# A change to a kernel

A Trainium2 kernel in raw Bass. Each change is traced through the code before it is run; then its result is given, and at the end why.

## The inputs

From the reference program:

~~~python
D_MODEL = 1024
BATCH = 1
SEQ = 2048
DEPTH = 1
DEC_BATCH = 8
DEC_SEQ = 1
PAST_LEN = 4096
PAGE_SIZE = 128
GLA_HEADS = 4
GLA_DV = D_MODEL // 2 // GLA_HEADS
GLA_DK = GLA_DV // 2
GLA_WIDTH = GLA_HEADS * GLA_DV
GLA_KWIDTH = GLA_HEADS * GLA_DK
GLA_RANK = 16
GLA_TAU = 16.0
GLA_CHUNK = 64
SWA_HEADS = 8
SWA_HD = 64
SWA_KV_HEADS = 2
SWA_GROUP = SWA_HEADS // SWA_KV_HEADS
SWA_WIDTH = SWA_HEADS * SWA_HD
SWA_KVWIDTH = SWA_KV_HEADS * SWA_HD
WINDOW = 128
MIX_WIDTH = GLA_WIDTH + SWA_WIDTH
EPS = 1e-6
NEG_INF = -1e30
SPLITS = (GLA_KWIDTH, GLA_KWIDTH, GLA_WIDTH, GLA_WIDTH, GLA_RANK,
          SWA_WIDTH, SWA_KVWIDTH, SWA_KVWIDTH, SWA_WIDTH)
IN_WIDTH = sum(SPLITS)
SPLIT_POINTS = [int(o) for o in np.cumsum(SPLITS)[:-1]]
kernel_name = "hymba_gla_swa_sink_step"
_drawn_inputs = setup_inputs
def setup_inputs(seed: int = 0) -> dict:
    key = jax.random.key(seed)
    ks = jax.random.split(key, 16)
    w_buf = min(WINDOW, PAST_LEN)
    f32 = jnp.float32
    return {
        "x_prompt": jax.random.normal(ks[0], (BATCH, SEQ, D_MODEL), f32),
        "x_sample": jax.random.normal(ks[1], (DEC_BATCH, DEC_SEQ, D_MODEL), f32),
        "state_gla": 0.5 * jax.random.normal(ks[2], (DEPTH, DEC_BATCH, GLA_HEADS, GLA_DK, GLA_DV), f32),
        "cache_win_k": jax.random.normal(ks[3], (DEPTH, DEC_BATCH, w_buf, SWA_KV_HEADS, SWA_HD), f32),
        "cache_win_v": jax.random.normal(ks[4], (DEPTH, DEC_BATCH, w_buf, SWA_KV_HEADS, SWA_HD), f32),
        "norm_in": 1.0 + 0.01 * jax.random.normal(ks[5], (DEPTH, D_MODEL), f32),
        "w_in": jax.random.normal(ks[6], (DEPTH, D_MODEL, IN_WIDTH), f32) * D_MODEL ** -0.5,
        "w_gate_up": jax.random.normal(ks[7], (DEPTH, GLA_RANK, GLA_KWIDTH), f32) * GLA_RANK ** -0.5,
        "b_gate": 0.1 * jax.random.normal(ks[8], (DEPTH, GLA_KWIDTH), f32),
        "gla_norm": 1.0 + 0.01 * jax.random.normal(ks[9], (DEPTH, GLA_DV), f32),
        "attn_sinks": 0.5 * jax.random.normal(ks[10], (DEPTH, SWA_HEADS), f32),
        "w_out": jax.random.normal(ks[11], (DEPTH, MIX_WIDTH, D_MODEL), f32) * MIX_WIDTH ** -0.5,
        "norm_f": 1.0 + 0.01 * jax.random.normal(ks[12], (D_MODEL,), f32),
    }
def setup_inputs(seed=0):
    import zlib
    import numpy as np
    out = dict(_drawn_inputs(seed))
    spreads = {}
    factors = {'norm_in': 3.645, 'gla_norm': 40.334, 'attn_sinks': 64.0, 'norm_f': 33.31}
    for name, (base, spread) in spreads.items():
        noise = np.random.default_rng([zlib.crc32(name.encode()), seed]).standard_normal(out[name].shape)
        drawn = base * np.exp(spread * noise) if base else spread * noise
        out[name] = __import__('jax').numpy.asarray(drawn.astype(out[name].dtype))
    for name, factor in factors.items():
        out[name] = (out[name] * factor).astype(out[name].dtype)
    return out
~~~

## The kernel

This version passes the check below. Parts that the changes do not touch are left out, as marked.

~~~python
from contextlib import ExitStack
import concourse.bass as bass
from concourse import mybir
F32 = mybir.dt.float32
F16 = mybir.dt.float16
BF16 = mybir.dt.bfloat16
I32 = mybir.dt.int32
ALU = mybir.AluOpType
ACT = mybir.ActivationFunctionType
AX = mybir.AxisListType
P = 128
D = 1024
# ... lines 13 to 19 left out
FT = HG * DK // P
KVH, GRP, HD = 2, 4, 64
# ... lines 22 to 42 left out
class Tile:
    def __init__(self, off, j=None):
        self.off, self.j = off, j
# ... lines 46 to 52 left out
    def static(self):
        return self.j is None
    @property
    def tokens(self):
        return NS if self.static and self.off == NT else P
    @property
    def sample(self):
        return self.static and self.off == NT
class Events:
    def __init__(self, sem, names):
        self.sem, self.names = sem, names
    def at(self, name, t):
        return t.n * len(self.names) + (self.names.index(name) + 1)
    def wait(self, eng, name, t):
        if not (t.static and t.off < 0):
            eng.wait_ge(self.sem, self.at(name, t))
class Ring:
    def __init__(self, banks, full, freed, order, tail=None, head=None):
        self.banks, self.full, self.freed, self.order = banks, full, freed, order
        self.tail = order if tail is None else tail
        self.head = [(u, n) for n in range(2) for u, _ in order] if head is None else head
# ... lines 74 to 77 left out
    def _in_head(self, t):
        return t.static and t.off < 2
    def bank(self, name, t):
        if self._in_head(t):
            return self.banks[self.head.index((name, t.off)) % 2]
        return self.banks[(len(self.order) * t.p + self._index(name, t)) % 2]
    def wait_full(self, eng, name, t):
        if self._in_head(t):
            eng.wait_ge(self.full, self.head.index((name, t.off)) + 1)
        else:
            eng.wait_ge(self.full, t.n * len(self.order) + (self._index(name, t) + 1))
    def wait_freed(self, eng, name, t):
        who = dict(self._list(t))[name]
        if self._in_head(t):
            before = self.head[:self.head.index((name, t.off)) + 1]
            eng.wait_ge(self.freed[who], sum(1 for u, _ in before if dict(self.order)[u] == who))
            return
        total = sum(1 for _, w in self.order if w == who)
        rank = [u for u, w in self._list(t) if w == who].index(name) + 1
        eng.wait_ge(self.freed[who], t.n * total + rank)
    def wait_free(self, eng, name, t):
        if self._in_head(t):
            i = self.head.index((name, t.off))
            if i >= 2:
                before, n = self.head[i - 2]
# ... lines 103 to 109 left out
def bcast(ap, axis, n):
    ap = ap.unsqueeze(axis)
    shape = list(ap.shape)
    shape[axis] = n
    return ap.broadcast_to(shape)
def hymba_step_kernel(nc, xT_d, xq_d, xsT_d, xs_d, w_d, gin_d, gout_d, wgu_d, bg_d, sink_d, normf_d, normfT_d,
                      state_d, kcT_d, vc_d, sinks_s_d, ident_d, tri_d, lvl_d, leafscan_d, band_d,
                      y_d, ys_d, Sp_d, kp_d, vp_d, Ss_d, ksT_d, vs_d):
    with ExitStack() as ctx:
        def sb(name, shape, dt=F32):
            return ctx.enter_context(nc.sbuf_tensor(name, shape, dt))
        def sem(name):
            return ctx.enter_context(nc.semaphore(name))
# ... lines 123 to 141 left out
        flex = sb("flex", [P, 8192])
        stage = [flex[:, 4096 * s:4096 * s + 4096] for s in range(2)]
        stage += [w[:, :, :].rearrange("p d c -> p (d c)").bitcast(F32) for w in (wo_hi, wo_lo)]
        at = [0]
        def part(n):
            at[0] += n
            return flex[:, at[0] - n:at[0]]
        xres = part(D)
        QE = part(4 * FT * P).rearrange("p (l f h c) -> p l f h c", l=4, f=FT, h=2)
        gates = part(D)
        PT = part(2 * 2 * P).rearrange("p (h k c) -> p h k c", h=2, k=2)
        KST = part(HG * DK)
        at[0] = 4096
        EX = part(8 * FT * P).rearrange("p (s f c) -> p s f c", s=8, f=FT)
        PR = part(2 * 2 * 2 * P).rearrange("p (s h c) -> p s h c", s=2, h=2)
        QL = part(FT * P).rearrange("p (f c) -> p f c", f=FT)
        AT = part(HG * P).rearrange("p (h c) -> p h c", h=HG)
        bsum = part(FT * P).rearrange("p (f c) -> p f c", f=FT)
        assert at[0] <= 8192
        lsum = sb("decay_sum_leaf", [P, FT, P])
        ogT_hi = sb("ogT_hi", [P, DT, P], F16)
        ogT_lo = sb("ogT_lo", [P, DT, P], F16)
# ... lines 164 to 170 stand in the diff
        leafscan = sb("leaf_scan", [P, 2, P])
        diag = sb("rstd_diag", [P, P])
        gin = sb("norm_in", [P, DT])
        gout = sb("gla_norm", [P, DT])
        wgu = sb("w_gate_up", [RANK, HG * DK])
        bg = sb("b_gate", [P, FT])
        sink = sb("sinks", [P, 8])
        nsink = sb("neg_sinks", [P, 8])
        wabs = sb("w_abs", [P, 2, DT])
        wcol = sb("w_col", [P, 4])
        gs = sb("w_scale", [P, 2, DT])
        inv = sb("inv_scale", [P, NG])
        invq = sb("inv_scale_q", [P, 2])
        ones = sb("ones", [P, 1])
        xst = sb("x_stat", [P, 2, 8])
        ost = sb("o_stat", [P, 8, HG])
        hst = sb("h_stat", [P, 8])
        wst = sb("win_stat", [P, 6, 8])
        amax = sb("row_max", [P, 4])
        isc = sb("row_unscale", [P, 2])
# ... lines 191 to 199 left out
        tail_out = sem("tail_out")
        w_row = sem("w_rowmax_done")
        w_max = sem("w_max_done")
        w_scaled = sem("w_scale_done")
        w_dve = sem("w_dve_steps")
        w_hi_done = sem("w_hi_done")
        w_lo_done = sem("w_lo_done")
        w_lo_pool = sem("w_lo_pool")
        w_in_place = sem("w_scaled_in_place")
        w_hi_pool = sem("w_hi_for_pool")
        first_in = sem("first_in")
        ones_set = sem("ones_set")
        init = sem("init_done")
        pj = Ring(banks[0:2], sem("proj_full"), {"act": sem("proj_freed_act"), "dve": sem("proj_freed_dve")},
                  [("bc", "dve"), ("gqk", "act"), ("sq", "act"), ("sklow", "dve"), ("gv", "dve"),
                   ("gg", "act"), ("sg", "act")],
                  [("bc", "dve"), ("gqk", "act"), ("sq", "act"), ("sklow", "dve"), ("gv", "dve"), ("low", "act"),
                   ("gates", "act"), ("z", "dve"), ("kt", "dve"), ("kv0", "dve"), ("kv1", "dve"), ("sc0", "dve"),
                   ("sc1", "dve"), ("kv2", "dve"), ("kv3", "dve"), ("pT", "dve"), ("pv", "dve"), ("o", "dve"),
                   ("ss", "dve"), ("y", "dve"), ("hs", "dve")],
# ... lines 220 to 226 stand in the diff
                  [("glT", "act"), ("z", "dve"), ("pt0", "dve"), ("pt1", "act"), ("pt2", "act"), ("pt3", "act"),
                   ("KST", "act"), ("SU", "dve"), ("og0", "dve"), ("og1", "dve")])
        act_u = Events(sem("act_norm"), ["ssq", "ln", "exp", "hi"])
        dve_u = Events(sem("dve_norm"), ["ms", "n0", "n1", "rstd", "diag", "lo"])
        act_g = Events(sem("act_gla"), ["az", "ez", "l1", "E"])
        dve_g = Events(sem("dve_gla"), ["mz", "la", "lc", "scan", "Q", "QF", "L16"])
# ... lines 233 to 240 stand in the diff
                                        "gsc1", "isc", "hms", "hn0", "hn1", "hr", "y"])
        act_o = Events(sem("act_out"), ["oss", "oln", "oexp", "hi0", "hi1", "hss", "hln", "hexp"])
        kT_in = sem("sample_keys_in")
        v_in = sem("sample_values_in")
        state_in = sem("sample_state_in")
        sx_in = sem("sample_x_in")
        smp = {"act": Events(sem("sample_act"), ["az", "ez", "l1", "a", "exp", "oln", "oexp", "hln", "hexp"]),
               "dve": Events(sem("sample_dve"), [
                   "mz", "km", "qz", "q2", "la", "kT", "qsz", "qs", "mx0", "mx", "nm", "esi", "sum", "den", "rden",
                   "pn", "sq", "n0", "n1", "rstd", "on", "gg", "am", "amc", "rsc", "rscs", "og", "hi", "lo",
                   "isc", "h0", "h1", "hsq", "hsum", "hn0", "hn1", "hr", "hn", "out"]),
               "pool": Events(sem("sample_pool"), ["am"])}
        w_at = [0]
        def wpart(n):
            w_at[0] += n
            return w_region[:, w_at[0] - n:w_at[0]]
        s_state = wpart(NS * FT * DV).rearrange("p (b f c) -> p b f c", b=NS, f=FT)
        s_kT = wpart(NS * P).rearrange("p (b c) -> p b c", b=NS)
        s_v = wpart(NS * P).rearrange("p (b c) -> p b c", b=NS)
        s_km = wpart(NS * HG * DK).rearrange("p (b c) -> p b c", b=NS)[0:NS]
# ... lines 261 to 284 left out
        def head(u, i):
            return (u // 2 * 2 + i) * KVH + u % 2
# ... lines 287 to 306 left out
        def _(sp):
            def load_x(t):
                n = t.tokens
                if not (t.static and t.off < 1):
# ... lines 311 to 316 left out
                if not (t.static and t.off < 1):
# ... lines 318 to 335 left out
            for dst, src in ((gout[:, :], gout_d), (wgu[:, :], wgu_d), (bg[:, :], bg_d), (sink[:, :], sink_d), (normf[:, :], normf_d),
                             (leafmask[:, :], tri_d), (lvlmask[:, :, :], lvl_d), (leafscan[:, :, :], leafscan_d),
                             (band[:, :, :], band_d), (s_sink[:, 0:1], sinks_s_d),
# ... lines 339 to 345 left out
            def body(t):
                n = t.tokens
                if not (t.static and t.off == 0):
                    sp.wait_ge(y_out, t.n * 16)
                sp.dma_start(xres, xq_d[bass.ds(t.n, 1)].rearrange("a p c -> (a p) c")).then_inc(xres_in, 16)
                if not (t.static and t.off + 2 > NT):
# ... lines 352 to 386 left out
        def _(pe):
# ... lines 388 to 413 left out
            def proj(t, name):
                if t.static and t.off <= 1:
# ... lines 416 to 419 left out
                dve_u.wait(pe, "lo", t)
                bank = pj.bank(name, t)
                if name == "gqk":
                    mm = features(t, bank, 0, COL[name], 4)
                elif name == "sq":
                    mm = features(t, bank, 0, COL[name], 4)
                elif name == "gates":
                    mm = features(t, bank, 0, COL["gg"], DT, step=NS)
                elif name == "sklow":
                    features(t, bank, 0, COL[name], 1)
                    mm = rows(t, bank, P, COL[name] + P, P + RANK)
                else:
                    mm = rows(t, bank, 0, COL[name], 512)
                mm.then_inc(pj.full, 1)
            def scores(t, pair):
                units = [f"s{2 * pair + h}" for h in range(KVH)]
                for name in units:
                    at_ring.wait_free(pe, name, t)
                if pair == 0:
                    pj.wait_freed(pe, "sq", t)
# ... lines 440 to 461 stand in the diff
                        c = (2 * i + kb) * P
                        tp = nc.tensor.transpose(bank[:, c:c + P], PR[:, u % 2, i, kb * P:kb * P + P], ident[:, :])
                tp.then_inc(tr.full, 1)
            def values(t, u):
                if u == 0 and not (t.static and t.off == 0):
                    dve_o.wait(pe, "sg", t + -1)
                tr.wait_freed(pe, f"pt{u}", t)
                h = u % 2
                for i in range(2):
                    c = (u // 2 * 2 + i) * P + h * HD
                    for kb in range(2):
                        mm = nc.tensor.matmul(accS[:, c:c + HD], PT[:, i, kb, :],
                                              vwin[:, t.p, kb, h * HD:h * HD + HD], start=kb == 0, stop=kb == 1)
                mm.then_inc(pe_pv.sem, 1)
            def turn_low(t):
                tr.wait_free(pe, "glT", t)
                pj.wait_freed(pe, "sklow", t)
                nc.tensor.transpose(tr.bank("glT", t)[0:RANK, 0:P], glow[:, t.p, :], ident[:, :]).then_inc(tr.full, 1)
            def gate_up(t):
                tr.wait_free(pe, "z", t)
# ... lines 482 to 487 left out
            def leaf_scores(t):
                for h in range(2):
                    at_ring.wait_free(pe, f"leaf{h}", t)
                dve_g.wait(pe, "QF", t)
                for f in range(FT):
                    for h in range(2):
                        r = h * DK
                        mm = nc.tensor.matmul(at_ring.bank(f"leaf{h}", t)[:, f * P:f * P + P],
                                              EX[r:r + DK, S_LEAFK, f, :], QL[r:r + DK, f, :], start=True, stop=True)
                        if f == FT - 1:
                            mm.then_inc(at_ring.full, 1)
            def level_scores(t, name, l0):
                at_ring.wait_free(pe, name, t)
                bank = at_ring.bank(name, t)
                for l in range(2):
                    for f in range(FT):
                        c = (l * FT + f) * P
                        mm = nc.tensor.matmul(bank[:, c:c + P], EX[:, l0 + l, f, :],
                                              QE[:, l0 + l, f].rearrange("p h c -> p (h c)"), start=True, stop=True)
                mm.then_inc(at_ring.full, 1)
            def turn_keys(t):
                tr.wait_free(pe, "KST", t)
                dve_g.wait(pe, "QF", t)
                for f in range(FT):
                    tp = nc.tensor.transpose(tr.bank("KST", t)[:, f * P:f * P + P], EX[:, S_STATE, f, :], ident[:, :])
                tp.then_inc(tr.full, 1)
            def gla_out(t):
                if not (t.static and t.off == 0):
                    dve_o.wait(pe, "gg", t + -1)
                    tr.wait_freed(pe, "SU", t + -1)
                at_ring.wait_freed(pe, "L2", t)
                pj.wait_freed(pe, "gv", t)
                for f in range(FT):
                    nc.tensor.matmul(accG[:, f * 2 * DV:(f + 1) * 2 * DV], EX[:, S_INTER, f, :],
                                     S_bd[:, f].rearrange("p h c -> p (h c)"), start=f == 0, stop=False,
                                     skip_group_check=True)
                for h in range(HG):
                    mm = nc.tensor.matmul(accG[:, h * DV:h * DV + DV], AT[:, h, :],
                                          gv[:, t.p, h * DV:h * DV + DV], start=False, stop=h == HG - 1,
                                          skip_group_check=True)
# ... lines 528 to 537 left out
            def turn_out(t, g):
# ... lines 539 to 543 left out
                for k in range(4):
                    c = (4 * g + k) * P
                    tp = nc.tensor.transpose(bank[:, k * P:k * P + n], gates[0:n, c:c + P], ident[0:n, 0:n])
                tp.then_inc(tr.full, 1)
            def out_proj(t, g):
                n = t.tokens
                name = f"y{g}"
                at_ring.wait_free(pe, name, t)
                if g == 0:
                    tr.wait_freed(pe, "og1", t)
                    if t.static and t.off == 0:
# ... lines 555 to 557 left out
                split_product(at_ring.bank(name, t)[0:n, :],
                              [(ogT_hi[:, f, 0:n], ogT_lo[:, f, 0:n], wo_hi[:, f, c:c + 512], wo_lo[:, f, c:c + 512])
                               for f in range(DT)]).then_inc(at_ring.full, 1)
# ... lines 561 to 564 left out
            def s_turn_low():
                bank = s_begin("low")
                pj.wait_freed(pe, "sklow", S)
                nc.tensor.transpose(bank[0:RANK, 0:NS], glow[0:NS, S.p, :], ident[0:NS, 0:NS]).then_inc(pj.full, 1)
# ... lines 569 to 575 left out
            def s_turn_keys():
                bank = s_begin("kt")
                for f in range(FT):
                    tp = nc.tensor.transpose(bank[0:NS, f * P:f * P + P], gk[:, S.p, f, 0:NS], ident[:, :])
# ... lines 580 to 596 left out
            def s_turn_probs():
                bank = s_begin("pT")
                after(pe, "dve_pn")
                for b in range(NS):
                    tp = nc.tensor.transpose(bank[:, 8 * b:8 * b + 8], s_p[:, b, :], ident[0:8, 0:8])
# ... lines 602 to 634 left out
            for name, n in pj.head[:-4]:
# ... lines 636 to 639 left out
            pe.wait_ge(init, 1)
            def body(t):
                nxt = t + 1
                early = t.static and t.off == 0
                turn_low(t)
                if early:
# ... lines 646 to 652 left out
                if early:
# ... lines 654 to 660 left out
                if not early:
# ... lines 662 to 671 left out
                if not early:
# ... lines 673 to 679 left out
                if not (t.static and t.off + 2 > NT):
# ... lines 681 to 728 left out
        def _(act):
# ... lines 730 to 733 left out
            def norm_rows(t):
# ... lines 735 to 738 left out
                nc.scalar.activation(s[:, 3:4], s[:, 2:3], ACT.Exp, scale=-0.5).then_inc(act_u.sem, 1)
            def split_u(t):
                n = t.tokens
                pj.wait_freed(act, "bc", t)
                if not (t.static and t.off < 2):
                    pj.wait_full(act, "sg", t + -2)
                nc.scalar.copy(u_hi[:, t.p, :, 0:n], xT[:, :, 0:n]).then_inc(act_u.sem, 1)
            def take_qk(t):
# ... lines 747 to 749 left out
                nc.scalar.activation(gq[:, t.p, :, 0:n], bank[:, 0:2, 0:n], ACT.Identity, scale=invq[:, 0:1])
                nc.scalar.activation(gk[:, t.p, :, 0:n], bank[:, 2:4, 0:n], ACT.Identity,
                                     scale=inv[:, 0:1]).then_inc(pj.freed["act"], 1)
            def take_sq(t):
# ... lines 754 to 756 left out
                nc.scalar.activation(sq[:, t.p, :, 0:n], bank[:, :, 0:n], ACT.Identity,
                                     scale=invq[:, 1:2]).then_inc(pj.freed["act"], 1)
            def take_gate(t, g):
                n, name = t.tokens, ("gg", "sg")[g]
                pj.wait_full(act, name, t)
                if g == 0 and not (t.static and t.off == 0):
                    tr.wait_full(act, "og1", t + -1)
                nc.scalar.activation(gates[0:n, g * 512:g * 512 + 512], pj.bank(name, t)[0:n, :], ACT.Silu,
                                     scale=inv[0:n, 4 + g:5 + g]).then_inc(pj.freed["act"], 1)
            def take_low(t):
                tr.wait_full(act, "glT", t)
                nc.scalar.copy(glT[:, :], tr.bank("glT", t)[0:RANK, 0:P]).then_inc(tr.freed["act"], 1)
            def log_gate(t):
                tr.wait_freed(act, "z", t)
                nc.scalar.activation(EX[:, 1], EX[:, 0], ACT.Abs).then_inc(act_g.sem, 1)
                act_g.wait(act, "az", t)
                nc.scalar.activation(EX[:, 1], EX[:, 1], ACT.Exp, scale=-1.0).then_inc(act_g.sem, 1)
                act_g.wait(act, "ez", t)
                nc.scalar.activation(EX[:, 1], EX[:, 1], ACT.Ln, bias=1.0).then_inc(act_g.sem, 1)
            def decays(t):
                dve_g.wait(act, "scan", t)
                nc.scalar.activation(EX[:, S_INTER], bsum[:, :, :], ACT.Exp, scale=1 / TAU)
                nc.scalar.activation(dec[:, :].unsqueeze(2), bsum[:, :, P - 1:P], ACT.Exp, scale=1 / TAU)
                pool_g.wait(act, "D", t)
# ... lines 781 to 799 stand in the diff
                nc.scalar.copy(PT[:, :, :, :].rearrange("p a b c -> p (a b c)"),
                               tr.bank(f"pt{f}", t)[:, :]).then_inc(tr.freed["act"], 1)
            def sink_term(t):
                dve_w.wait(act, "esi", t)
                nc.scalar.activation(wst[:, 2, :], wst[:, 2, :], ACT.Exp).then_inc(act_w.sem, 1)
            def take_kst(t):
                tr.wait_full(act, "KST", t)
                nc.scalar.copy(KST[:, :], tr.bank("KST", t)[:, 0:2 * P]).then_inc(tr.freed["act"], 1)
            def head_norm(t):
                n = t.tokens
                pe_o.wait(act, "o", t)
                for h in range(HG):
                    sq_ = nc.scalar.activation(junk[0:n, h * DV:h * DV + DV], accG[0:n, h * DV:h * DV + DV], ACT.Square,
                                               accum_out=ost[0:n, 0, h:h + 1])
                sq_.then_inc(act_o.sem, 1)
                dve_o.wait(act, "oms", t)
                nc.scalar.activation(ost[0:n, 2, :], ost[0:n, 1, :], ACT.Ln).then_inc(act_o.sem, 1)
                act_o.wait(act, "oln", t)
                nc.scalar.activation(ost[0:n, 3, :], ost[0:n, 2, :], ACT.Exp, scale=-0.5).then_inc(act_o.sem, 1)
            def take_out(t, g):
# ... lines 820 to 823 left out
            def final_norm(t):
                n = t.tokens
                at_ring.wait_freed(act, "y1", t)
# ... lines 827 to 831 left out
                nc.scalar.activation(hst[0:n, 3:4], hst[0:n, 2:3], ACT.Exp, scale=-0.5).then_inc(act_o.sem, 1)
            def split_w(g):
# ... lines 834 to 838 left out
                for d in range(DVE_TILES[g]):
                    h = nc.scalar.activation(hi[:, d], src[:, d], ACT.Identity, scale=gs[:, g % 2, d:d + 1])
                h.then_inc(w_hi_done, 1)
                for d in range(DVE_TILES[g], DT):
                    h = nc.scalar.activation(src[:, d], src[:, d], ACT.Identity, scale=gs[:, g % 2, d:d + 1])
# ... lines 844 to 849 left out
            def s_low():
                pj.wait_full(act, "low", S)
                nc.scalar.copy(glT[:, 0:NS], pj.bank("low", S)[0:RANK, 0:NS]).then_inc(pj.freed["act"], 1)
            def s_take_gates():
                pj.wait_full(act, "gates", S)
                bank = pj.bank("gates", S)[:, 0:DT * NS].rearrange("p (d b) -> p d b", d=DT)
                nc.scalar.activation(s_gates[:, 0:4], bank[:, 0:4], ACT.Silu, scale=inv[:, 4:5])
                nc.scalar.activation(s_gates[:, 4:8], bank[:, 4:8], ACT.Silu, scale=inv[:, 5:6]
                                     ).then_inc(pj.freed["act"], 1)
                nc.scalar.preload_act_table_set(LOG_EXP_SET)
            def s_log_gate():
# ... lines 861 to 863 left out
                s_step(s_z[:, 1], s_z[:, 1], ACT.Exp, scale=-1.0)
                after(act, "act_ez")
                s_step(s_z[:, 1], s_z[:, 1], ACT.Ln, bias=1.0)
            def s_decay():
                after(act, "dve_la")
                s_step(s_z[:, 4], s_z[:, 3], ACT.Exp, scale=1 / TAU)
            def s_probs():
                after(act, "dve_esi")
                pj.wait_freed(act, "sc1", S)
                nc.scalar.activation(s_p, s_p, ACT.Exp)
                s_step(s_st[:, 3, :], s_st[:, 2, :], ACT.Exp)
            def s_rsqrt(x, ln, out, ready, names):
# ... lines 876 to 878 left out
                s_step(out, ln, ACT.Exp, scale=-0.5)
            for dst, src in ((ident[:, :], ident_d), (gin[:, :], gin_d)):
# ... lines 881 to 885 left out
            for g in range(NG):
                if g == NG - 1:
# ... lines 888 to 890 left out
                    probs(Tile(0), 0)
                    probs(Tile(0), 1)
# ... lines 893 to 905 left out
            def body(t):
                nxt = t + 1
                early = t.static and t.off == 0
                if not early:
# ... lines 910 to 912 left out
                    probs(t, 0)
                    probs(t, 1)
                    take_sq(nxt)
                decays(t)
                if early:
                    act.wait_ge(w_lo_done, NG)
                    act.wait_ge(w_lo_pool, NG)
                probs(t, 2)
                take_pt(t, 1)
                probs(t, 3)
# ... lines 923 to 925 left out
                if early:
# ... lines 927 to 930 left out
                if not (t.static and t.off + 2 > NT):
# ... lines 932 to 935 left out
                if not (t.static and t.off + 2 > NT):
# ... lines 937 to 940 left out
                if not (t.static and t.off + 2 > NT):
# ... lines 942 to 948 left out
            probs(t, 0)
            probs(t, 1)
            take_sq(S)
            decays(t)
            probs(t, 2)
            take_pt(t, 1)
            probs(t, 3)
# ... lines 956 to 971 left out
        def _(dve):
            V = nc.vector
            def rsqrt_step(ev, names, a, y0, tmp, y, t, gain=1.0):
# ... lines 975 to 979 left out
                V.scalar_tensor_tensor(out=y, in0=tmp, scalar=1.5 * gain, in1=y0, op0=ALU.add,
                                       op1=ALU.mult).then_inc(ev.sem, 1)
                ev.wait(dve, names[2], t)
            def mean_square(t):
                s = xst[0:t.tokens, t.p]
                act_u.wait(dve, "ssq", t)
                V.tensor_scalar(s[:, 1:2], s[:, 0:1], 1.0 / D, EPS, ALU.mult, ALU.add).then_inc(dve_u.sem, 1)
            def norm_x(t):
# ... lines 988 to 990 left out
                if not (t.static and t.off == 0):
                    pj.wait_full(dve, "bc", t + -1)
                V.tensor_scalar(diag[0:n, 0:n], ident[0:n, 0:n], s[:, 5:6], None, ALU.mult).then_inc(dve_u.sem, 1)
            def scale_u(t):
# ... lines 995 to 997 left out
                V.tensor_tensor(xT[:, :, 0:n], xT[:, :, 0:n], bcast(pj.bank("bc", t)[:, 0:n], 1, DT),
                                ALU.mult).then_inc(pj.freed["dve"], 1)
# ... lines 1000 to 1004 left out
            def take_kv(t):
# ... lines 1006 to 1014 left out
                V.tensor_scalar(glow[0:n, t.p, :], bank[0:n, 2 * P:2 * P + RANK], inv[0:n, 2:3], None,
                                ALU.mult).then_inc(pj.freed["dve"], 1)
            def take_gv(t):
                n = t.tokens
                pj.wait_full(dve, "gv", t)
                V.tensor_scalar(gv[0:n, t.p, :], pj.bank("gv", t)[0:n, :], inv[0:n, 3:4], None,
                                ALU.mult).then_inc(pj.freed["dve"], 1)
            def take_z(t):
                tr.wait_full(dve, "z", t)
                bank = tr.bank("z", t)
                for f in range(FT):
                    z = V.tensor_scalar(EX[:, 0, f, :], bank[:, f * P:f * P + P], bg[:, f:f + 1], None, ALU.add)
                z.then_inc(tr.freed["dve"], 1)
                tr.wait_freed(dve, "z", t)
                V.tensor_scalar(EX[:, 2], EX[:, 0], 0.0, None, ALU.min).then_inc(dve_g.sem, 1)
            def sums(t):
# ... lines 1031 to 1036 left out
                for f in range(FT):
                    V.tensor_tensor_scan(bsum[:, f, :], leafscan[:, 0, :], EX[:, 2, f, :], 0.0, ALU.mult, ALU.add)
                    sc = V.tensor_tensor_scan(lsum[:, f, :], leafscan[:, 1, :], EX[:, 3, f, :], 0.0, ALU.mult, ALU.add)
                sc.then_inc(dve_g.sem, 1)
            def factors(t):
                act_g.wait(dve, "E", t)
                for l, s in enumerate(LEVELS):
                    for h in range(2):
                        r = h * DK
                        late = lambda ap: ap.rearrange("p f (b c) -> p f b c", c=2 * s)[:, :, :, s:2 * s]
                        V.tensor_tensor(QE[r:r + DK, l, :, h, :].rearrange("p f (b c) -> p f b c", c=s),
# ... lines 1048 to 1051 left out
                V.tensor_tensor(EX[:, 0:6], EX[:, 0:6], bcast(gk[:, t.p], 1, 6), ALU.mult).then_inc(dve_g.sem, 1)
            def assemble_leaves(t):
                for h in range(2):
                    at_ring.wait_full(dve, f"leaf{h}", t)
                    V.tensor_tensor(heads_of(h), at_ring.bank(f"leaf{h}", t)[:, 0:FT * P].rearrange(
                        "p (f c) -> p f c", f=FT), bcast(leafmask[:, :], 1, FT), ALU.mult
                                    ).then_inc(at_ring.freed["dve"], 1)
            def assemble_levels(t):
                at_ring.wait_freed(dve, "leaf1", t)
                at_ring.wait_full(dve, "L1", t)
                lv = at_ring.bank("L1", t)[:, :].rearrange("p (l h c) -> p l h c", l=2, h=HG)
                V.tensor_copy(AT[0:64, :, 64:128], lv[0:64, 0])
                V.tensor_copy(AT[0:32, :, 32:64], lv[0:32, 1, :, 0:32])
                V.tensor_copy(AT[64:96, :, 96:128], lv[64:96, 1, :, 32:64]).then_inc(at_ring.freed["dve"], 1)
                at_ring.wait_freed(dve, "L1", t)
                at_ring.wait_full(dve, "L2", t)
                if not (t.static and t.off == 0):
                    pe_pv.wait(dve, "pv3", t + -1)
                V.tensor_copy(kwin[:, 1 - t.p, 0:P], kwin[:, t.p, P:2 * P])
                masked_copy(t, 2).then_inc(dve_g.sem, 1)
                dve_g.wait(dve, "L16", t)
                V.tensor_copy(vwin[:, 1 - t.p, 0, :], vwin[:, t.p, 1, :]).then_inc(win_kept.sem, 1)
                masked_copy(t, 3).then_inc(at_ring.freed["dve"], 1)
            def heads_of(h):
                return AT.rearrange("p (f h) c -> p f h c", h=2)[:, :, h, :]
            def masked_copy(t, l):
                s = LEVELS[l]
                return V.copy_predicated(
                    AT.rearrange("p h (b c) -> p h b c", c=2 * s)[:, :, :, s:2 * s],
                    bcast(lvlmask[:, l, :].bitcast(I32).rearrange("p (b c) -> p b c", c=s), 1, HG),
                    at_ring.bank("L2", t)[:, (l - 2) * 256:(l - 1) * 256].rearrange(
                        "p (h b c) -> p h b c", h=HG, c=s))
            def update_state(t):
                tr.wait_full(dve, "SU", t)
                bank = tr.bank("SU", t)
                for h in range(HG):
                    r, f = DK * (h % 2), h // 2
                    s = S_bd[r:r + DK, f, h % 2, :]
# ... lines 1090 to 1104 stand in the diff
                    pe_pv.wait(dve, f"pv{f - 1}", t)
                elif not (t.static and t.off == 0):
                    pe_pv.wait(dve, "pv3", t + -1)
# ... lines 1108 to 1114 stand in the diff
                dve_w.wait(dve, "den", t)
                V.reciprocal(wst[:, 5, :], wst[:, 4, :]).then_inc(dve_w.sem, 1)
            def gate_window(t):
                n = t.tokens
                pool_w.wait(dve, "gs", t)
                pe_pv.wait(dve, "pv3", t)
                V.tensor_tensor(gates[0:n, 512:1024], gates[0:n, 512:1024], accS[0:n, :], ALU.mult
                                ).then_inc(dve_o.sem, 1)
                dve_o.wait(dve, "sg", t)
                V.tensor_reduce(amax[0:n, 0:1], gates[0:n, 512:1024], AX.X, ALU.max, apply_absolute_value=True
                                ).then_inc(dve_o.sem, 1)
            def mean_heads(t):
                o = ost[0:t.tokens]
                act_o.wait(dve, "oss", t)
                V.tensor_scalar(o[:, 1, :], o[:, 0, :], 1.0 / DV, EPS, ALU.mult, ALU.add).then_inc(dve_o.sem, 1)
            def gate_gla(t):
                n = t.tokens
                o = ost[0:n]
                act_o.wait(dve, "oexp", t)
                rsqrt_step(dve_o, ["on0", "on1", "orstd"], o[:, 1, :], o[:, 3, :], o[:, 4, :], o[:, 5, :], t)
# ... lines 1135 to 1140 left out
            def scale_rows(t):
# ... lines 1142 to 1144 left out
                V.tensor_reduce(a[:, 1:2], gates[0:n, 0:512], AX.X, ALU.max, apply_absolute_value=True
# ... lines 1146 to 1157 left out
            def take_out(t, g):
# ... lines 1159 to 1161 left out
                V.tensor_tensor(ogT_lo[:, 4 * g:4 * g + 4, 0:n], bank[:, :, 0:n], ogT_hi[:, 4 * g:4 * g + 4, 0:n],
                                ALU.subtract).then_inc(tr.freed["dve"], 1)
            def residual(t, groups=range(OUT_GROUPS)):
# ... lines 1165 to 1167 left out
                for g in groups:
                    at_ring.wait_full(dve, f"y{g}", t)
                    x = xres[0:n, g * 512:g * 512 + 512]
                    V.scalar_tensor_tensor(out=x, in0=at_ring.bank(f"y{g}", t)[0:n, :], scalar=isc[0:n, g:g + 1],
                                           in1=x, op0=ALU.mult, op1=ALU.add).then_inc(at_ring.freed["dve"], 1)
            def final_norm(t):
# ... lines 1174 to 1176 left out
                V.tensor_scalar(h[:, 1:2], h[:, 0:1], 1.0 / D, EPS, ALU.mult, ALU.add).then_inc(dve_o.sem, 1)
# ... lines 1178 to 1183 left out
            def max_w(g):
# ... lines 1185 to 1188 left out
                V.tensor_reduce(wabs[:, s, :], staged(g), AX.X, ALU.max, apply_absolute_value=True).then_inc(w_dve, 1)
# ... lines 1190 to 1192 left out
                V.tensor_reduce(wcol[:, 0:1], wabs[:, s, :], AX.X, ALU.max, apply_absolute_value=True
# ... lines 1194 to 1216 left out
            def s_freed(ins):
                ins.then_inc(pj.freed["dve"], 1)
            def s_take_z():
                pj.wait_full(dve, "z", S)
                for f in range(FT):
                    z = V.tensor_scalar(s_z[:, 0, f, :], pj.bank("z", S)[:, f * NS:f * NS + NS], bg[:, f:f + 1], None,
                                        ALU.add)
# ... lines 1224 to 1226 left out
            def s_take_keys():
# ... lines 1228 to 1230 left out
                s_done(V.tensor_tensor(s_km, bcast(s_kt, 1, NS), bcast(ident[0:NS, 0:NS], 2, HG * DK), ALU.mult))
# ... lines 1232 to 1251 left out
            def s_row_max():
                for i in range(2):
                    pj.wait_full(dve, f"sc{i}", S)
                    s_done(V.tensor_reduce(s_st[:, 0, 4 * i:4 * i + 4], pj.bank(f"sc{i}", S)[0:8, :].rearrange(
                        "p (b c) -> p b c", b=4), AX.X, ALU.max, negate=True))
# ... lines 1257 to 1259 left out
                for i in range(2):
                    s_freed(V.tensor_tensor(s_p[:, 4 * i:4 * i + 4, :], pj.bank(f"sc{i}", S)[0:8, :].rearrange(
                        "p (b c) -> p b c", b=4), bcast(s_st[:, 1, 4 * i:4 * i + 4], 2, P), ALU.add))
                s_done(V.tensor_scalar(s_st[:, 2, :], s_st[:, 1, :], s_sink[:, 0:1], None, ALU.add))
            def s_normalise():
                after(dve, "act_exp")
                s_done(V.tensor_reduce(s_st[:, 4, :], s_p, AX.X, ALU.add))
                after(dve, "dve_sum")
                s_done(V.tensor_tensor(s_st[:, 5, :], s_st[:, 4, :], s_st[:, 3, :], ALU.add))
# ... lines 1269 to 1271 left out
                s_done(V.tensor_tensor(s_p, s_p, bcast(s_st[:, 6, :], 2, P), ALU.mult))
            def s_states(r):
# ... lines 1274 to 1277 left out
                for b in range(2):
                    for f in range(FT):
                        s = s_state[:, 2 * r + b, f, :]
                        c = (2 * b + f) * DV
                        up = V.scalar_tensor_tensor(out=s, in0=s, scalar=s_z[:, 4, f, 2 * r + b:2 * r + b + 1],
                                                    in1=pj.bank(f"kv{r}", S)[:, c:c + DV], op0=ALU.mult, op1=ALU.add)
# ... lines 1284 to 1295 left out
            def s_squares():
# ... lines 1297 to 1302 left out
                s_freed(V.tensor_scalar(s_on[:, 1, :], pj.bank("ss", S)[:, 0:NS * HG], 1.0 / DV, EPS, ALU.mult,
                                        ALU.add))
# ... lines 1305 to 1312 left out
            def s_split_out():
                after(dve, "dve_gg")
                pj.wait_freed(dve, "pv", S)
                s_done(V.tensor_reduce(s_am[:, 0, :], s_og.rearrange("p d b -> p b d"), AX.X, ALU.max,
# ... lines 1317 to 1324 left out
                s_done(V.tensor_tensor(s_og, s_og, bcast(s_am[:, 4, :], 1, DT), ALU.mult))
# ... lines 1326 to 1330 left out
            def s_residual():
# ... lines 1332 to 1334 left out
                s_freed(V.tensor_tensor(s_y, pj.bank("y", S)[:, 0:DT * NS].rearrange("p (d b) -> p d b", d=DT),
                                        bcast(s_am[:, 5, :], 1, DT), ALU.mult))
                pj.wait_freed(dve, "y", S)
                half = DT // OUT_GROUPS
                for g in range(OUT_GROUPS):
                    k = slice(g * half, g * half + half)
                    s_done(V.scalar_tensor_tensor(out=s_y[:, k], in0=s_y[:, k],
                                                  scalar=inv[:, len(GROUPS) + g:len(GROUPS) + g + 1], in1=s_x[:, k],
                                                  op0=ALU.mult, op1=ALU.add))
# ... lines 1344 to 1346 left out
                s_done(V.tensor_reduce(s_hn[:, 0, :], s_h2.rearrange("p d b -> p b d"), AX.X, ALU.add))
                pj.wait_full(dve, "hs", S)
                s_freed(V.tensor_scalar(s_hn[:, 1, :], pj.bank("hs", S)[:, 0:NS], 1.0 / D, EPS, ALU.mult, ALU.add))
            def s_final_norm():
# ... lines 1351 to 1353 left out
                s_done(V.tensor_tensor(s_y, s_y, bcast(s_hn[:, 5, :], 1, DT), ALU.mult))
                after(dve, "dve_hn")
                s_done(V.tensor_tensor(s_y, s_y, bcast(normfT[:, :], 2, NS), ALU.mult))
# ... lines 1357 to 1362 left out
            scale_w(0)
            split_u(Tile(0))
            max_w(1)
            for g in range(NG):
                if g == NG - 1:
                    dve.wait_ge(w_lo_done, g)
                    dve.wait_ge(w_lo_pool, g)
                    take_z(Tile(0))
                    row_max(Tile(0), 0)
                    row_max(Tile(0), 1)
                    sums(Tile(0))
                lo_w(g, 0, 2)
                if g + 1 < NG:
                    scale_w(g + 1)
                lo_w(g, 2, DVE_TILES[g])
                if g == 2:
                    split_u(Tile(1))
                if g + 2 < NG:
                    max_w(g + 2)
                if g == 0:
# ... lines 1383 to 1389 stand in the diff
                    V.memset(vwin[:, 0, 0, :], 0.0)
                    V.memset(S_bd[:, :, :, :], 0.0).then_inc(init, 1)
                    norm_x(Tile(1))
                    scale_u(Tile(1))
                if g == 2:
                    take_kv(Tile(0))
                if g == 4:
                    take_gv(Tile(0))
                    take_kv(Tile(1))
                if g == 5:
                    take_gv(Tile(1))
            dve.wait_ge(w_lo_done, NG)
            dve.wait_ge(w_lo_pool, NG)
            V.memset(QE, 0.0)
            def body(t):
                nxt = t + 1
                early = t.static and t.off == 0
                if not early:
                    take_z(t)
                    row_max(t, 0)
                    row_max(t, 1)
                    sums(t)
                take_pt(t, 0)
                row_max(t, 2)
                row_max(t, 3)
                factors(t)
                if not early:
                    take_kv(nxt)
                assemble_leaves(t)
                denominators(t)
                assemble_levels(t)
                if not early:
                    take_gv(nxt)
                if not (t.static and t.off + 2 > NT):
                    mean_square(t + 2)
                gate_window(t)
                mean_heads(t)
                update_state(t)
                gate_gla(t)
                scale_rows(t)
                take_out(t, 0)
                take_out(t, 1)
                if not (t.static and t.off + 2 > NT):
                    norm_x(t + 2)
                if not (t.static and t.off + 2 > NT):
                    scale_u(t + 2)
                    split_u(t + 2)
                residual(t)
# ... lines 1438 to 1441 left out
            row_max(t, 0)
            row_max(t, 1)
# ... lines 1444 to 1446 left out
            row_max(t, 2)
            row_max(t, 3)
# ... lines 1449 to 1482 left out
        def _(pool):
# ... lines 1484 to 1503 left out
            def gates_over_sums(t):
                dve_w.wait(pool, "rden", t)
                pj.wait_freed(pool, "sg", t)
                g = gates[:, 512:1024].rearrange("p (h c) -> p h c", h=8)
                G.tensor_tensor(g, g, bcast(wst[:, 5, :], 2, HD), ALU.mult).then_inc(pool_w.sem, 1)
# ... lines 1509 to 1516 left out
            def body(t):
                if not (t.static and t.off == 0):
# ... lines 1519 to 1531 left out
def kernel(**inputs):
# ... lines 1533 to 1557 left out
    band = np.stack([np.where(ok, 0.0, -1e30), np.where(ok & (key >= P), 0.0, -1e30)], 1)
    arrays = {
# ... lines 1560 to 1575 left out
        "ident": np.eye(P, dtype=np.float32),
# ... lines 1577 to 1579 left out
        "band": band.astype(ml_dtypes.bfloat16),
# ... lines 1581 to 1602 left out
~~~

## The check

Each version is built for the chip and then run in the instruction-level simulator with its race detector on. The run must end, and the outputs must be finite and agree with the reference within bounds. A version can fail by a data race, a semaphore race, a deadlock, NaN or inf, wrong values, a read of memory that it has not written, or a refusal by the build. The simulator fills memory that was never written with NaN and refuses most reads of bytes that still belong to an earlier tile.

## Change 1, to the kernel above

~~~diff
--- before.py
+++ after.py
@@ -164,7 +164,6 @@
         junk = sb("junk", [P, D], BF16)
         glT = sb("g_lowT", [RANK, P])
         ident = sb("ident", [P, P])
-        ident_b = sb("ident_bf16", [P, P], BF16)
         band = sb("band_bf16", [P, 2, 2 * P], BF16)
         leafmask = sb("leaf_mask", [P, P])
         lvlmask = sb("level_mask", [P, 4, DK])
@@ -220,7 +219,7 @@
                   [("bc", 0), ("gqk", 0), ("bc", 1), ("sq", 0), ("sklow", 0), ("gqk", 1), ("sq", 1), ("gv", 0),
                    ("sklow", 1), ("gv", 1), ("gg", 0), ("sg", 0), ("gg", 1), ("sg", 1)])
         at_ring = Ring(banks[2:4], sem("attn_full"), {"act": sem("attn_freed_act"), "dve": sem("attn_freed_dve")},
-                       [("s0", "act"), ("s1", "act"), ("s2", "act"), ("s3", "act"),
+                       [("s0", "dve"), ("s1", "dve"), ("s2", "dve"), ("s3", "dve"),
                         ("leaf0", "dve"), ("leaf1", "dve"), ("L1", "dve"), ("L2", "dve"),
                         ("y0", "dve"), ("y1", "dve")])
         tr = Ring(banks[4:6], sem("turn_full"), {"act": sem("turn_freed_act"), "dve": sem("turn_freed_dve")},
@@ -233,8 +232,8 @@
         pool_g = Events(sem("pool_gla"), ["D"])
         pool_w = Events(sem("pool_win"), ["gs"])
         win_kept = Events(sem("window_kept"), ["win"])
-        dve_w = Events(sem("dve_win"), ["mx0", "nm0", "mx1", "nm1", "mx2", "nm2", "mx3", "nm3", "esi", "den", "rden"])
-        act_w = Events(sem("act_win"), ["es"])
+        dve_w = Events(sem("dve_win"), ["esi", "den", "rden"])
+        act_w = Events(sem("act_win"), ["p0", "p1", "p2", "p3", "es"])
         pe_pv = Events(sem("pe_pv"), ["pv0", "pv1", "pv2", "pv3"])
         pe_o = Events(sem("pe_gla_out"), ["o"])
         dve_o = Events(sem("dve_out"), ["sg", "amw", "oms", "on0", "on1", "orstd", "gg", "am", "amc", "rsc", "gsc0",
@@ -440,22 +439,18 @@
                     pj.wait_freed(pe, "sklow", t)
                     if not (t.static and t.off == 0):
                         win_kept.wait(pe, "win", t + -1)
-                first = 1 if t.static and t.off == 0 else 0
-                for name in units:
-                    nc.tensor.matmul(at_ring.bank(name, t)[:, :].rearrange("p (h c) -> p h c", h=2), ident_b[:, :],
-                                     bcast(band[:, first], 1, 2), start=True, stop=False, skip_group_check=True)
                 for i in range(2):
                     for h, name in enumerate(units):
                         r = h * HD
                         mm = nc.tensor.matmul(at_ring.bank(name, t)[:, i * 2 * P:(i + 1) * 2 * P],
                                               sq[r:r + HD, t.p, 2 * pair + i, :], kwin[r:r + HD, t.p, :],
-                                              start=False, stop=True, skip_group_check=True)
+                                              start=True, stop=True)
                         if i == 1:
                             mm.then_inc(at_ring.full, 1)
             def turn_probs(t, u):
                 name = f"pt{u}"
                 tr.wait_free(pe, name, t)
-                at_ring.wait_freed(pe, f"s{u}", t)
+                act_w.wait(pe, f"p{u}", t)
                 bank = tr.bank(name, t)
                 for i in range(2):
                     for kb in range(2):
@@ -781,19 +776,13 @@
                 nc.scalar.activation(EX[:, S_LEAFK], EX[:, S_LEAFQ], ACT.Exp, scale=-1 / TAU)
                 nc.scalar.activation(EX[:, 0:5], EX[:, 0:5], ACT.Exp, scale=1 / TAU)
                 nc.scalar.activation(EX[:, S_LEAFQ], EX[:, S_LEAFQ], ACT.Exp, scale=1 / TAU).then_inc(act_g.sem, 1)
-            def probs(t, f):
-                name = f"s{f}"
-                bank = at_ring.bank(name, t)
-                dve_w.wait(act, f"nm{f}", t)
-                if f >= 2:
-                    tr.wait_full(act, f"pt{f - 2}", t)
-                elif not (t.static and t.off == 0):
-                    tr.wait_full(act, f"pt{f + 2}", t + -1)
+            def probs(t, u):
+                at_ring.wait_freed(act, f"s{u}", t)
                 for i in range(2):
-                    k = head(f, i)
-                    e = nc.scalar.activation(PR[:, f % 2, i, :], bank[:, i * 2 * P:(i + 1) * 2 * P], ACT.Exp,
+                    k = head(u, i)
+                    e = nc.scalar.activation(PR[:, u % 2, i, :], PR[:, u % 2, i, :], ACT.Exp, scale=-1.0,
                                              bias=wst[:, 0, k:k + 1], accum_out=wst[:, 1, k:k + 1])
-                e.then_inc(at_ring.freed["act"], 1)
+                e.then_inc(act_w.sem, 1)
             def take_pt(t, f):
                 tr.wait_full(act, f"pt{f}", t)
                 pe_pv.wait(act, f"pv{f - 1}", t)
@@ -1090,15 +1079,19 @@
                     up = V.scalar_tensor_tensor(out=s, in0=s, scalar=dec[r:r + DK, f:f + 1],
                                                 in1=bank[r:r + DK, f * DV:f * DV + DV], op0=ALU.mult, op1=ALU.add)
                 up.then_inc(tr.freed["dve"], 1)
-            def row_max(t, f):
-                at_ring.wait_full(dve, f"s{f}", t)
-                k = head(f, 0)
-                V.tensor_reduce(wst[:, 3, k:k + 3:2],
-                                at_ring.bank(f"s{f}", t)[:, :].rearrange("p (h c) -> p h c", h=2),
-                                AX.X, ALU.max, negate=True).then_inc(dve_w.sem, 1)
-                dve_w.wait(dve, f"mx{f}", t)
-                V.tensor_tensor(wst[:, 0, k:k + 3:2], wst[:, 3, k:k + 3:2], nsink[:, k:k + 3:2],
-                                ALU.min).then_inc(dve_w.sem, 1)
+            def row_max(t, u):
+                at_ring.wait_full(dve, f"s{u}", t)
+                if u >= 2:
+                    tr.wait_full(dve, f"pt{u - 2}", t)
+                elif not (t.static and t.off == 0):
+                    tr.wait_full(dve, f"pt{u + 2}", t + -1)
+                first = 1 if t.static and t.off == 0 else 0
+                for i in range(2):
+                    k = head(u, i)
+                    m = V.tensor_tensor_reduce(PR[:, u % 2, i, :], at_ring.bank(f"s{u}", t)[:, i * 2 * P:(i + 1) * 2 * P],
+                                               band[:, first], -1.0, nsink[:, k:k + 1], ALU.add, ALU.min,
+                                               wst[:, 0, k:k + 1])
+                m.then_inc(at_ring.freed["dve"], 1)
             def take_pt(t, f):
                 tr.wait_full(dve, f"pt{f}", t)
                 if f > 0:
@@ -1108,7 +1101,7 @@
                 V.tensor_copy(PT[:, :, :, :].rearrange("p a b c -> p (a b c)"),
                               tr.bank(f"pt{f}", t)[:, :]).then_inc(tr.freed["dve"], 1)
             def denominators(t):
-                dve_w.wait(dve, "nm3", t)
+                at_ring.wait_freed(dve, "s3", t)
                 V.tensor_tensor(wst[:, 2, :], wst[:, 0, :], sink[:, :], ALU.add).then_inc(dve_w.sem, 1)
                 act_w.wait(dve, "es", t)
                 V.tensor_tensor(wst[:, 4, :], wst[:, 1, :], wst[:, 2, :], ALU.add).then_inc(dve_w.sem, 1)
@@ -1383,7 +1376,6 @@
                     mean_square(Tile(1))
                 if g == 1:
                     dve.wait_ge(const_in, 16 * 11)
-                    V.tensor_copy(ident_b[:, :], ident[:, :])
                     V.tensor_scalar(s_sink[:, 1:2], s_sink[:, 0:1], -1.0, None, ALU.mult)
                     V.tensor_scalar(nsink[:, :], sink[:, :], -1.0, None, ALU.mult)
                     V.memset(kwin[:, 0, 0:P], 0.0)
~~~

### Trace

1. The diff, hunk by hunk.
- SBUF: `ident_b` goes.
- `at_ring`: s0 to s3 are now freed by "dve"; `freed["act"]` has no member left.
- Events: `dve_w` shrinks to esi, den, rden; `act_w` grows to p0..p3, es.
- PE `scores`: the two band matmuls go and the score matmuls get `start=True`.
- `turn_probs` waits on `act_w` p{u} instead of s{u} freed.
- ACT `probs`: reads PR instead of the bank, in place, scale -1.0, and increments `act_w`.
- DVE `row_max`: `tensor_tensor_reduce` from the bank and `band` into PR and `wst[:,0,k]`, with waits on pt units.
- `denominators` waits on s3 freed.
- The prologue drops the `ident_b` copy.

2. Are any uses of `ident_b` left? Its printed uses are the allocation, the copy and the band matmul, and all three leave together. `const_in` still waits for 16*11. The printed constant list has gout, wgu, bg, sink, normf, tri, lvl, leafscan, band and sinks_s, with its end left out. `band` is therefore in that set, and the DVE wait at g == 1 precedes the first `row_max` at g == NG-1.

3. What do the counts give? `Events.at` derives from the list length, so `dve_w` gives esi at 3n+1, den at 3n+2, rden at 3n+3, with one increment each in `denominators`. `row_max` no longer increments it. `act_w` gives p0..p3 at 5n+1..5n+4 and es at 5n+5. ACT issues p0 and p1 for tile 0 in the prologue, and p2 and p3 in the body. The `sink_term` call is in left-out lines; it needs esi, which DVE issues after s3 is freed, and DVE waits es before reaching tile n+1's `row_max`. So es(n) cannot follow p0(n+1), whose wait is s0 freed of n+1.

4. The attention ring. `wait_freed` takes the owner from `order`. In tile 0, s0..s3 are ranks 1..4 of freed["dve"], leaf0 is 5, and y1 is 10; tile 1's s0 is 11. A middle tile n gives 10n+1. DVE increments in the order row_max 0,1,2,3, leaf0, leaf1, L1, L2, y0, y1, which matches the list. For `wait_free`, s2 waits s0, leaf0 waits s2 and leaf1 waits s3, all on that one counter. No printed line reads the "act" counter directly.

5. Are bank accesses covered? The last reader of s{u}'s bank is now DVE's i=1 instruction, whose completion frees it. The i=0 instruction precedes it on the DVE, a strict FIFO. ACT no longer touches the bank, so s2 written by PE after s0 freed is safe. No PSUM conflict arises.

6. Does `start=True` twice in one bank lose data? s0 receives columns 0:256 then 256:512. The Trainium skill's PSUM page says `first_mm` clears bits, not data, over the bank. The second matmul leaves columns 0:256 in place, and nothing accumulates later. Rows 0..63 write one bank (s0) and rows 64..127 the other (s1), so different row tiles do not share a bank.

7. Operands of the new instruction. PR is 1024 columns viewed as s=2, h=2, c=256; `PR[:, u%2, i, :]` is [128,256]. The bank slice is [128,256] fp32 and `band[:, first]` is [128,256] bf16. Only one tensor input is in PSUM, and both start at partition 0. `nsink[:, k:k+1]` is a [P,1] pointer, written at g == 1 many instructions earlier. The argument order reads as out, in0, in1, scale, initial scalar, op0, op1, accumulator; the Trainium skill does not say how this builder spells it.

8. Values. Under that reading out = -(s+band) and the accumulator is min(nsink, -(s+band)) = -max(sink, s+band). The old code computed min(-max(s), -sink), which is the same number. ACT then evaluates exp(-1.0*PR + bias) = exp(s+band-m). A masked element gives PR = 1e30, whose exponent argument is about -1e30, finite, result 0. If scaling were applied after the reduction instead, `nsink` as seed would be odd, but nothing printed suggests it. Head index: u=0 gives k=0,2; u=1 gives 1,3; u=2 gives 4,6; u=3 gives 5,7; this matches the old stride k:k+3:2.

9. PR hazards. Slot 0 serves u=0 and u=2. DVE writes u=2 after `tr.wait_full(dve, "pt0", t)`, so PE has read slot 0, and PE itself waited for ACT's p0. For u=0 in tile 1, the wait is pt2 of tile 0; u=1 waits pt3. On tile 0 there is no earlier reader. ACT reads after s{u} freed, and PE reads after p{u}. All three handoffs are ordered.

10. PR in the prologue. PR sits at flex 6144..7168, inside stage[1]. DVE now writes it at g == NG-1 after `w_lo_done` and `w_lo_pool` reach g, directly behind `take_z`, which writes EX in the same stage. Does group NG-1 still stage there? `staged` is left out, but `take_z` already overwrites stage[1] there, while `memset(QE)` in stage[0] waits for NG. That places the last group elsewhere than stage[1].

11. The `wst` rows. Row 0 column k is rewritten in tile t+1 only after pt{u+2} of t, or pt{u-2} of t+1, hence after ACT's probs for that column in tile t. `denominators` reads row 0 after s3 freed, by which time every accumulator of the earlier DVE instructions has been issued and finished in order. Its reading of row 0 is behind the esi increment, which ACT's es and the DVE wait cover before tile t+1. Row 1: ACT writes it for t+1 after s0 freed of t+1, later than DVE's den.

12. Deadlock: DVE `row_max(t,3)` now waits for pt1 full before `factors`. Must PE wait for `factors` before turning pt1? Turning pt1 needs z freed (DVE, earlier) and p1 (ACT, before `decays`). Both are already available. In the old order, `leaf_scores` waited on s3 freed, which came from ACT probs(3), behind `tr.wait_full` of pt1. So PE's turn of pt1 had to stand before `leaf_scores`. Then `values(t,0)` needs pt0 freed, from `take_pt(t,0)`, ahead of row_max 2. What of projections? gv(nxt) needs sq freed, given by `take_sq(nxt)` before `decays`. In the body after tile 0, gg(nxt) needs `take_kv(nxt)`, behind `factors`; its place in PE's body is left out, and no printed line puts it before pt1.

13. ACT in that stretch: probs 2 waits s2 freed, from row_max 2, which needs s2 full and pt0 full. `take_pt(t,1)` waits pt1 full and pv0. probs 3 waits row_max 3, which needs pt1 full, not `take_pt`. `decays` waits for `sums`, ahead of both. In tile 0 the same holds with `sums` and probs 0,1 in the prologue. The final tile calls row_max 0,1 then 2,3 around left-out lines of the same kind. No cycle closes.

14. Weighing. No printed line yields a fault. The riskiest new access is DVE's write of PR while PE may still be transposing it, closed by `tr.wait_full(dve, f"pt{u - 2}", t)` and `pt{u + 2}` of t-1. What remains is the form of `tensor_tensor_reduce` at the build, and the unseen place of gg on PE. The forecast is that it passes.

Verdict before the run: it passes the check (chance of passing: 80 in 100).

### Result

The version failed with a data race.

~~~text
RaceCondition: Single-core race (core 0)
WRITE(flex) without proper synchronization with prior op WRITE(flex) which is DVE instruction #138, but this WRITE is only synchronized with DVE instructions through #137.
Prior Instruction I-5183 : DVE Memset wait:S[w_lo_pool]>=8 out=[dt.float32@flex_set+1024:[[8192, 128], [1, 1024]]] mode=Const constant=0 
Current Instruction I-5195 : DVE TensorTensor wait:S[act_gla]>=4 out=[dt.float32@flex_set+1024:[[8192, 64], [128, 2], [1, 64]]] in=[dt.float32@gla_q_set+64:[[512, 64], [128, 2], [1, 64]], dt.float32@flex_set+4160:[[8192, 64], [128, 2], [1, 64]]] op=AluOpType.mult 
~~~

## Trying a fix

The prior write, DVE #138, is `V.memset(QE, 0.0)`, behind the wait on `w_lo_pool`. The current write is the first QE product in `factors` of tile 0, behind `act_gla` >= 4, event "E". The memset increments nothing, and "E" follows `scan`, which DVE issued before it, so the known progress ends at #137. The old `row_max` closed this by accident: `dve_w.wait(dve, f"mx{f}", t)` for units 2 and 3 made DVE wait for its own later reduce. Change 1 dropped that wait, and program order alone does not order the two writes. DVE must again wait for its own completion between them. Waiting at the end of `row_max` for s{u} freed also restores the lost sync points in every tile, including the final calls beside left-out lines; an increment on the memset would mend only this pair.

~~~diff
--- before.py
+++ after.py
@@ -1093,4 +1093,5 @@
                                                wst[:, 0, k:k + 1])
                 m.then_inc(at_ring.freed["dve"], 1)
+                at_ring.wait_freed(dve, f"s{u}", t)
             def take_pt(t, f):
                 tr.wait_full(dve, f"pt{f}", t)
~~~

The wait after unit 2 counts an increment of a DVE instruction issued behind the memset, so #138 is known complete before `factors`. Ranks 1 to 4 of the ten "dve" units match the order of increments, only DVE raises that counter, and the waited instruction already stands ahead, so neither a deadlock nor a semaphore race arises. No space changes. The remaining risk is a later fault hidden by this one, in left-out lines or in the values of `tensor_tensor_reduce`; a pass is likely. Chance of passing: 83 in 100.

The patched version passed the check.

The run confirms that the patched version passes; it was not run on a chip. The waits cure the fault but over-order: for the pair in the message, one after unit 2 or 3 of tile 0 is enough, and `denominators` now repeats one. The bound #137 is the message's, but it does not follow from `scan`, which precedes the last `lo_w` calls; it likely comes from `dve.wait_ge(w_lo_done, NG)`, whose increments stand in left-out lines.

## Why change 1 failed

The rule that decides is that the checker demands a semaphore path to a write's completion, or an explicit drain; DVE issue order does not count. A DVE wait on a later DVE increment covers the earlier DVE instructions. Before the change, the mx2 and mx3 waits, there for the row maximum, gave this cover. The pt0, pt1, s2 and s3 waits rest on steps from before the memset.

On a chip (not run) harm is unlikely. The Trainium skill calls the VectorE queue strict FIFO and reports that one intervening DVE op removed a measured stale read; five stand here. It measures no write after write, so this is an inference.

The trace in hindsight. Step 1 recorded only that "`dve_w` shrinks to esi, den, rden", and step 3 that "`row_max` no longer increments it". Neither listed the removed `dve_w.wait(dve, f"mx{f}", t)` as a wait of the DVE on itself, nor asked what else it ordered. Step 10 did quote `memset(QE)`, but used it only to place the last weight group. No step paired it with the first write in `factors`, a few printed calls later in `body`.

PE's order in its body is left out, so the printed lines alone could not exclude every path through PE; the message does.

Step 5 said the i=0 instruction "precedes it on the DVE, a strict FIFO", and step 11 said accumulators "finished in order". Both hold: the increment sits on the later DVE instruction, and a wait on it covers the earlier ones. The patched version uses the same fact for the memset. Step 14's "No printed line yields a fault" was false.

To carry over. When a change drops a wait of an engine on its own semaphore, list every earlier read and write of that engine that the wait covered, such as a one-time memset, and find another semaphore path, or an explicit drain, from its completion to the next conflicting access, since this checker does not accept DVE issue order.
